# A change to a kernel

A Trainium2 kernel in Tile. Each change is traced through the code before it is run; then its result is given, and at the end why.

## The inputs

From the reference program:

~~~python
D_MODEL = 1024
BATCH = 1
SEQ = 256
DEPTH = 1
D_MIX = D_MODEL
N_ATTN_HEADS = 8
ATTN_HEAD_DIM = 64
D_ATTN = N_ATTN_HEADS * ATTN_HEAD_DIM
D_POOL = D_MIX - D_ATTN
POOL_WINDOWS = (2, 4, 8, 16)
N_POOL_GROUPS = len(POOL_WINDOWS)
POOL_GROUP_DIM = D_POOL // N_POOL_GROUPS
D_IN = 3 * D_ATTN + D_POOL
MOBA_BLOCK = 256
MOBA_TOPK = 3
Q_CHUNK = 32
N_MEM = 256
XA_HEADS = 4
XA_HEAD_DIM = D_MODEL // XA_HEADS
D_FF = 2816
MACARON_WEIGHT = 0.5
RMS_EPS = 1e-6
kernel_name = "hybrid_moba_pool_macaron_block"
_drawn_inputs = setup_inputs
def setup_inputs(seed: int = 0) -> dict:
    key = jax.random.key(seed)
    ks = jax.random.split(key, 24)
    def nrm(k, shape, fan_in):
        return jax.random.normal(k, shape, jnp.float32) * fan_in ** -0.5
    def gain(k, shape):
        return 1.0 + 0.1 * jax.random.normal(k, shape, jnp.float32)
    L = DEPTH
    return {
        "x": jax.random.normal(ks[0], (BATCH, SEQ, D_MODEL), jnp.float32),
        "mem": jax.random.normal(ks[1], (BATCH, N_MEM, D_MODEL), jnp.float32),
        "ffn1_pre_g": gain(ks[2], (L, D_MODEL)),
        "ffn1_w_gate": nrm(ks[3], (L, D_MODEL, D_FF), D_MODEL),
        "ffn1_w_up": nrm(ks[4], (L, D_MODEL, D_FF), D_MODEL),
        "ffn1_w_down": nrm(ks[5], (L, D_FF, D_MODEL), D_FF),
        "ffn1_post_g": gain(ks[6], (L, D_MODEL)),
        "mix_pre_g": gain(ks[7], (L, D_MODEL)),
        "w_in": nrm(ks[8], (L, D_MODEL, D_IN), D_MODEL),
        "pool_w": nrm(ks[9], (L, N_POOL_GROUPS, POOL_GROUP_DIM, POOL_GROUP_DIM), POOL_GROUP_DIM),
        "pool_scale": gain(ks[10], (L, D_POOL)),
        "w_out": nrm(ks[11], (L, D_MIX, D_MODEL), D_MIX),
        "mix_post_g": gain(ks[12], (L, D_MODEL)),
        "xa_pre_g": gain(ks[13], (L, D_MODEL)),
        "mem_g": gain(ks[14], (L, D_MODEL)),
        "xa_wq": nrm(ks[15], (L, D_MODEL, XA_HEADS * XA_HEAD_DIM), D_MODEL),
        "xa_wkv": nrm(ks[16], (L, D_MODEL, 2 * XA_HEADS * XA_HEAD_DIM), D_MODEL),
        "xa_wo": nrm(ks[17], (L, XA_HEADS * XA_HEAD_DIM, D_MODEL), XA_HEADS * XA_HEAD_DIM),
        "xa_post_g": gain(ks[18], (L, D_MODEL)),
        "ffn2_pre_g": gain(ks[19], (L, D_MODEL)),
        "ffn2_w_gate": nrm(ks[20], (L, D_MODEL, D_FF), D_MODEL),
        "ffn2_w_up": nrm(ks[21], (L, D_MODEL, D_FF), D_MODEL),
        "ffn2_w_down": nrm(ks[22], (L, D_FF, D_MODEL), D_FF),
        "ffn2_post_g": gain(ks[23], (L, D_MODEL)),
    }
def setup_inputs(seed=0):
    import zlib
    import numpy as np
    out = dict(_drawn_inputs(seed))
    spreads = {}
    factors = {}
    for name, (base, spread) in spreads.items():
        noise = np.random.default_rng([zlib.crc32(name.encode()), seed]).standard_normal(out[name].shape)
        drawn = base * np.exp(spread * noise) if base else spread * noise
        out[name] = __import__('jax').numpy.asarray(drawn.astype(out[name].dtype))
    for name, factor in factors.items():
        out[name] = (out[name] * factor).astype(out[name].dtype)
    return out
~~~

## The kernel

This version passes the check below. Parts that the changes do not touch are left out, as marked.

~~~python
import numpy as np
import concourse.bass as bass
import concourse.bacc as bacc
import concourse.tile as tile
from concourse import mybir
from concourse.bass_utils import run_bass_kernel_spmd
F32 = mybir.dt.float32
F32R = mybir.dt.float32r
AF = mybir.ActivationFunctionType
ALU = mybir.AluOpType
AX = mybir.AxisListType
PSUM = bass.MemoryType.PSUM
P = 128
D = 1024
S = 256
ND = D // P
NF = 2816 // P
HEADS = 8
XH = 4
WINDOWS = (2, 4, 8, 16)
EPS = 1e-6
NEG = -1e30
PAD = 16
# ... lines 24 to 30 stand in the diff
    def __init__(self):
        self.steps, self.tiles = [], []
    def add(self, run, tiles=()):
        self.steps.append(run)
        self.tiles.extend(tiles)
class Weights:
    def __init__(self, nc, pools, dram, tiles):
        self.nc, self.pools, self.dram = nc, pools, dram
        self.tiles = tiles
        self.n_units = len(tiles) // UNIT
        self.made, self.pos = 0, 0
        self.raw, self.split = {}, {}
        self.later = []
        self.pace = []
    def _load(self, u, n=2):
        if u >= self.n_units or u in self.raw:
            return
        n = min(n, self.n_units - u)
        t = self.pools["raw"].tile([P, 2, UNIT * P], F32, name="wraw")
        self.nc.sync.dma_start(t[:, :n, :], self.dram[u:u + n].rearrange("u p n -> p u n"))
        for i in range(n):
            self.raw[u + i] = t[:, i, :]
    def _make(self, u, engine=None):
        self._load(u)
        raw = self.raw[u]
        hi = self.pools["hi"].tile([P, UNIT * P], F32R, name="whi")
        lo = self.pools["lo"].tile([P, UNIT * P], F32R, name="wlo")
        if engine is None:
            ffn = self.tiles[u * UNIT][0].startswith("ffn")
            engine = "dve" if ffn or u % 3 else "pool"
        eng = self.nc.gpsimd if engine == "pool" else self.nc.vector
        self.nc.scalar.copy(hi, raw)
        eng.tensor_tensor(lo, raw, hi.bitcast(F32), op=ALU.subtract)
# ... lines 64 to 71 stand in the diff
            raw = pair[:, u % 2, :]
# ... lines 73 to 89 stand in the diff
        while self.later:
            self.later.pop(0)()
    def get(self, n=1):
        u, i = divmod(self.pos, UNIT)
        if i == 0:
            ahead, engine = self.pace.pop(0) if self.pace else (LEAD, None)
            while self.made <= min(u + ahead, self.n_units - 1):
                self._make(self.made, engine)
                self.made += 1
            now, self.later = self.later, []
            for run in now:
                run()
        self.pos += n
        assert i + n <= UNIT
        hi, lo = self.split[u]
        s = slice(i * P, (i + n) * P)
        return hi[:, s], lo[:, s]
def build(nc, io, tiles_only=False):
    pr = Program()
    st = {}
    def small(name="sm"):
        return st["psm"].tile([P, 512], F32, name=name, tag="sm")
    def accum():
        return st["pacc"].tile([P, 512], F32, name="acc")
    def tmp(shape, name, **kw):
        return st["tmp"].tile(shape, F32, name=name, **kw)
    def keep(shape, name):
        return st["keep"].tile(shape, F32, name=name)
    def xsplit():
        return st["xs"].tile([P, ND, 2 * S], F32R, name="xs")
    def gain(name, c):
        j = GAINS.index(name) * ND + c
        return st["gain"][:, j:j + 1]
    def half_gain(c):
        return st["half"][:, c:c + 1]
    def defer(run):
        st["w"].defer(run)
    def table(func):
        pr.add(lambda: st["tc"].keep_in_program_order(nc.scalar.preload_act_table(func)))
    def product(o, w, X, first, last):
        hi, lo = w
        nc.tensor.matmul(o, lo, X[:, :S], start=first, stop=False, skip_group_check=True)
        nc.tensor.matmul(o, hi, X[:, :S], start=False, stop=False, skip_group_check=True)
# ... lines 133 to 141 stand in the diff
        nc.vector.scalar_tensor_tensor(X[:, k, S:], src, g, X[:, k, :S].bitcast(F32),
                                       op0=ALU.mult, op1=ALU.subtract)
    def split_plain(X, k, src, eng=nc and nc.vector):
        nc.scalar.copy(X[:, k, :S], src)
        eng.tensor_tensor(X[:, k, S:], src, X[:, k, :S].bitcast(F32), op=ALU.subtract)
    def chunk(name, X, nk, col, evac, alloc=accum):
        def run():
            ps = alloc()[:, :S]
            for k in range(nk):
                product(ps, st["w"].get(), st[X][:, k, :], k == 0, k == nk - 1)
            evac(ps)
        pr.add(run, [(name, k * P, col) for k in range(nk)])
    def pair(name, X, cols, done, between=None, alloc=accum):
        names = [name] * 2 if isinstance(name, str) else name
        box = []
        def half(s):
            def run():
                if s == 0:
                    box.append(alloc())
                for k in range(ND):
                    product(halves(box[0])[s], st["w"].get(), st[X][:, k, :], s == k == 0, k == ND - 1)
                if s:
                    done(box[0])
            return run
        for s in range(2):
            pr.add(half(s), [(names[s], k * P, cols[s]) for k in range(ND)])
            if between and not s:
                between()
    def group(name, X, cols, done, before=None, hi_first=False):
        def run():
            ps = [accum() for _ in range(2)]
            o = [h for p in ps for h in halves(p)]
            def by_lo(ws, k, first):
                for i, (hi, lo) in enumerate(ws):
                    nc.tensor.matmul(o[i], lo, st[X][:, k, :S], start=first and i % 2 == 0,
                                     stop=k == ND - 1 and hi_first, skip_group_check=True)
            def by_hi(ws, k, first):
                for i, (hi, lo) in enumerate(ws):
                    nc.tensor.matmul(o[i], hi, st[X][:, k, :S], start=first and i % 2 == 0,
                                     stop=False, skip_group_check=True)
                    nc.tensor.matmul(o[i], hi, st[X][:, k, S:], start=False,
                                     stop=k == ND - 1 and not hi_first, skip_group_check=True)
            steps = (by_hi, by_lo) if hi_first else (by_lo, by_hi)
            for k in range(ND):
                if before:
                    before(k)
                ws = [st["w"].get() for _ in cols]
                for i, by in enumerate(steps):
                    by(ws, k, k == i == 0)
            done(ps)
        names = [name] * len(cols) if isinstance(name, str) else name
        pr.add(run, [(n, k * P, c) for k in range(ND) for n, c in zip(names, cols)])
    def rows(name, X, c0, done):
        box = []
        def step(q):
            def run():
                if q == 0:
                    box.extend([accum(), accum()])
                for k in (2 * q, 2 * q + 1):
                    hi, lo = st["w"].get(4)
                    for t in range(2):
                        a = st[X][:, k, t * P:(t + 1) * P]
                        b = st[X][:, k, S + t * P:S + (t + 1) * P]
                        nc.tensor.matmul(box[t], a, hi, start=k == 0, stop=False)
                        nc.tensor.matmul(box[t], a, lo, start=False, stop=False)
                        nc.tensor.matmul(box[t], b, hi, start=False, stop=k == ND - 1)
                if q == 3:
                    done(box)
# ... lines 210 to 232 stand in the diff
        for t in range(2):
# ... lines 234 to 269 stand in the diff
        w = st["w"].get(UNIT)
        for t in range(2):
            for d in HALVES:
                row_product(X, st["acc"], k, first, False, t, d, w)
# ... lines 274 to 292 stand in the diff
        nc.scalar.activation(s[:, 5:6], s[:, last:last + 1], AF.Sqrt, bias=s[:, 4:5], scale=1.0 / D)
        nc.vector.reciprocal(s[:, 6:7], s[:, 5:6])
        return s[:, 6:7]
    def quarter(i):
        return slice(i * S, (i + 1) * S)
    def row_add(t, d, r):
        x = st["xt"][:, t, d]
        nc.vector.scalar_tensor_tensor(x, st["ys"][:, t, d], r, x, op0=ALU.mult, op1=ALU.add)
    def x_turn(t, chunks, alloc):
        ps = alloc()
# ... lines 303 to 323 stand in the diff
            nc.scalar.activation(st[nxt][:, c, t * P:(t + 1) * P], st["turned", t, c], AF.Copy, scale=gain(pre, c))
        def x_lo(t, c):
            X = st[nxt]
            nc.vector.scalar_tensor_tensor(X[:, c, S + t * P:S + (t + 1) * P], st["turned", t, c], gain(pre, c),
                                           X[:, c, t * P:(t + 1) * P].bitcast(F32), op0=ALU.mult, op1=ALU.subtract)
        def products():
            st["w"].pace = [(LEAD, None)] * (LATE - 1) + [(LEAD - 1, None)]
            ws = [st["w"].get(UNIT) for _ in ks]
            st["w"].flush()
            st["ys"] = keep([P, 2, D], "y")
            r = row_root(row_sums(parts, ks, ws, 0, factor))
            st[nxt] = xsplit()
            st["xsum"] = tmp([P, 2, 2], "xsum")
            for d in HALVES:
                row_add(0, d, r)
            box["sums"] = row_sums(parts, ks, ws, 1, factor)
            x_turn(0, range(4), small)
            x_turn(0, range(4, 8), small)
        def middle():
            r = box["r"] = row_root(box["sums"])
            if not fillers:
                x_hi(0, 0)
                row_add(1, slice(0, P), r)
                x_hi(0, 1)
                return
            for c in range(ND):
# ... lines 350 to 355 left out
            def run():
                cs = range(4 * i, 4 * i + 4)
                x_turn(1, cs, accum)
                if i == 0:
                    for c in range(4, 8):
                        x_lo(0, c)
                for c in cs:
                    x_hi(1, c)
                    x_lo(1, c)
            return run
        def ahead():
            r = box["r"]
            x_turn(1, (0,), accum)
            row_add(1, slice(P, S), r)
# ... lines 370 to 377 left out
        def before(j):
# ... lines 379 to 381 left out
                st["w"].pace = [(2, "dve"), (2, "pool"), (2, "dve"), (3, "dve"), (3, None), (3, None)]
            if j % 2 == 1 and j < 7 and not fillers:
                c = j + 1
                x_turn(1, (c, c + 1), accum)
                for k in (c, c + 1):
                    x_hi(0, k)
                    x_hi(1, k)
                if c < 6:
                    row_add(1, quarter(c // 2 + 1), box["r"])
                for k in (c, c + 1):
# ... lines 392 to 398 stand in the diff
            pr.add(*f)
            pr.add(turned(i))
        if not fillers:
# ... lines 402 to 448 stand in the diff
            def half(s):
                def run():
                    ps = (accum, small)[s]()
                    for k in range(ND):
                        hi, lo = st["w"].get()
                        x = st[X][:, k, :]
# ... lines 455 to 501 stand in the diff
    def last_rows(parts, ks, weights):
        def run():
            ws = [st["w"].get(UNIT) for _ in ks]
            st["w"].flush()
            ys = st["ys"] = keep([P, 2, D], "y")
            for t in range(2):
                r = row_root(row_sums(parts, ks, ws, t, 0.5))
                for i in range(4):
                    d = quarter(i)
                    o, x = ys[:, t, d], st["xt"][:, t, d]
                    if i == 3:
                        nc.scalar.activation(o, o, AF.Copy, scale=r)
                        nc.gpsimd.tensor_tensor(o, o, x, op=ALU.add)
                    else:
                        nc.vector.scalar_tensor_tensor(o, o, r, x, op0=ALU.mult, op1=ALU.add)
                for a, b in ((0, 256), (256, 512), (512, 1024)):
                    nc.sync.dma_start(io["out"][t * P:(t + 1) * P, a:b], ys[:, t, a:b])
        pr.add(run, weights)
    def self_scores(c):
        ps = [small("sc"), small("sc")]
        for lo, n, m in ((P, S, 0), (0, P, S)):
            for h in range(2):
                o = 64 * h
                q, k = st["qk"][o:o + 64, c, lo:lo + P], st["qk"][o:o + 64, 4 + c, :n]
# ... lines 526 to 528 left out
    def self_softmax(h, ps):
        slope = 2.0 ** (-8.0 * (h + 1) / HEADS)
        s = st["ps"][:, h, :]
        nc.vector.scalar_tensor_tensor(s, ps[:, :3 * P], 0.125 / slope, st["bias"], op0=ALU.mult, op1=ALU.add)
        m = st["mid"].tile([P, 8], F32, name="mx", bufs=8)
        nc.vector.tensor_reduce(m[:, 0:1], s[:, :S], axis=AX.X, op=ALU.max)
        nc.vector.tensor_reduce(m[:, 1:2], s[:, S:], axis=AX.X, op=ALU.max)
        nc.vector.tensor_scalar(m[:, 2:4], m[:, 0:2], -slope, None, op0=ALU.mult)
        nc.scalar.activation(s[:, :S], s[:, :S], AF.Exp, bias=m[:, 2:3], scale=slope, accum_out=m[:, 4:5])
        nc.scalar.activation(s[:, S:], s[:, S:], AF.Exp, bias=m[:, 3:4], scale=slope, accum_out=m[:, 5:6])
        def finish():
            nc.vector.reciprocal(m[:, 6:8], m[:, 4:6])
            nc.vector.tensor_scalar(s[:, :S], s[:, :S], m[:, 6:7], None, op0=ALU.mult)
            nc.gpsimd.tensor_tensor(s[:, S:], s[:, S:], m[:, 7:8].to_broadcast([P, P]), op=ALU.mult)
        defer(finish)
    def self_turn(h, alloc=small):
        s = st["ps"][:, h, :]
        pt = alloc()
        nc.tensor.transpose(pt[:, :P], s[:, S:], st["ident"])
        nc.tensor.transpose(pt[:, P:S], s[:, :P], st["ident"])
        nc.tensor.transpose(pt[:, S:S + P], s[:, P:S], st["ident"])
        nc.scalar.copy(s, pt[:, :3 * P])
    def self_values(c):
        po, v = small("po"), st["v"]
        for h in (2 * c, 2 * c + 1):
            o, s = 64 * (h % 2), st["ps"][:, h, :]
            nc.tensor.matmul(po[o:o + 64, :S], v[:, 0, h * 64:(h + 1) * 64], s[:, :S], start=True, stop=False,
                             skip_group_check=True)
            nc.tensor.matmul(po[o:o + 64, P:S], v[:, 1, h * 64:(h + 1) * 64], s[:, S:], start=False, stop=True,
                             skip_group_check=True)
# ... lines 559 to 565 left out
    def pool_windows(g):
# ... lines 567 to 572 left out
        while w < WINDOWS[g]:
            b = st["self"].tile([P, W], F32, name="win", bufs=2)
            last = 2 * w == WINDOWS[g]
            if not last:
                nc.gpsimd.tensor_copy(b[:, :w], cur[:, :w])
            lo = PAD if last else w
# ... lines 579 to 585 left out
        nc.tensor.matmul(po[:, :S], st["poolw"][:, g, :], st["dlt", g], start=True, stop=True)
        X, sc = st["xs_mixo"], st["half"][:, g:g + 1]
# ... lines 588 to 590 left out
    def xa_scores(h):
        q, k = st["xs_q"], st["xk"]
        ps = small("xsc")
        for t in range(2):
            o = ps[:, t * S:(t + 1) * S]
            for c in (2 * h, 2 * h + 1):
                hi, lo = q[:, c, t * P:(t + 1) * P], q[:, c, S + t * P:S + (t + 1) * P]
# ... lines 598 to 606 left out
        for t in range(2):
            nc.scalar.activation(s[:, t, :], ps[:, t * S:(t + 1) * S], AF.Exp, bias=m[:, 2 + t:3 + t],
                                 scale=st["rq"][:, t:t + 1], accum_out=m[:, 4 + t:5 + t])
        def finish():
            nc.vector.reciprocal(m[:, 6:8], m[:, 4:6])
            for t in range(2):
                nc.vector.tensor_scalar(s[:, t, :], s[:, t, :], m[:, 6 + t:7 + t], None, op0=ALU.mult)
        defer(finish)
    def xa_turn(h):
# ... lines 616 to 621 left out
        X = st["xs_pt"][:, 2 * h:2 * h + 2, :]
# ... lines 623 to 625 left out
    def xa_values(h):
        X = st["xs_xao"]
        vh, vl = st["xvh"], st["xvl"]
        po = accum()
        for e in range(2):
            o = po[:, e * S:(e + 1) * S]
            for mt in range(2):
                c = slice((2 * h + e) * P, (2 * h + e + 1) * P)
# ... lines 634 to 638 left out
        hi, lo = X[:, 2 * h:2 * h + 2, :S], X[:, 2 * h:2 * h + 2, S:]
        nc.scalar.copy(hi, po)
        nc.vector.tensor_tensor(lo, po, hi.bitcast(F32), op=ALU.subtract)
    def seam(on):
        pr.add(("seam", on))
    def side(func, *args):
        pr.add(lambda: func(*args))
    def collect(emit, *args, **kw):
        held = pr.steps, pr.tiles
        pr.steps, pr.tiles = [], []
        emit(*args, **kw)
        (run,), t = pr.steps, pr.tiles
        pr.steps, pr.tiles = held
        return run, t
    def v_done(ps):
        for t in range(2):
            nc.scalar.activation(st["v"][:, t, :], ps[t], AF.Copy, scale=st["rx"][:, t:t + 1])
    def xv_done(off):
        def done(ps):
            for t in range(2):
                hi, lo = st["xvh"][:, t, off:off + 512], st["xvl"][:, t, off:off + 512]
                nc.scalar.copy(hi, ps[t])
                nc.vector.tensor_tensor(lo, ps[t], hi.bitcast(F32), op=ALU.subtract)
        return done
    def split_pair(X, c, ps):
        ps = ps.rearrange("p (i s) -> p i s", i=2)
        hi, lo = X[:, c:c + 2, :S], X[:, c:c + 2, S:]
        nc.scalar.copy(hi, ps)
        nc.vector.tensor_tensor(lo, ps, hi.bitcast(F32), op=ALU.subtract)
# ... lines 668 to 694 stand in the diff
        st["qk"] = st["self"].tile([P, ND, S], F32, name="qk")
        st["v"] = st["self"].tile([P, 2, 512], F32, name="v")
    waiting = []
    def k_out(c):
        return lambda ps: waiting.append(lambda: split_pair(st["xk"], c, ps))
    def k_flush():
        while waiting:
            waiting.pop(0)()
    def collect(emit, *args, **kw):
        held = pr.steps, pr.tiles
        out = []
        add = pr.add
        pr.add = lambda run, tiles=(): out.append((run, tiles))
        emit(*args, **kw)
        pr.add = add
        return out
    K = [collect(pair, "xa_wkv", "xs_mem", [c * P, (c + 1) * P], k_out(c)) for c in range(0, ND, 2)]
    V = [s for half in range(2)
         for s in rows("xa_wkv", "xs_mem", D + 512 * half, xv_done(512 * half))]
    vv = rows("w_in", "xs_mix", D, v_done)
    def fill(q):
        pr.add(*q.pop(0))
    def fill_pair():
        for run in K.pop(0):
            pr.add(*run)
    def from_ffn1(parts, ks, weights):
        def to_mid():
# ... lines 722 to 728 stand in the diff
    pr.add(("open", "self"))
    pr.add(enter_self)
    side(post_load, 1)
    held = {}
    group("w_in", "xs_mix", [c * P for c in range(4)], lambda ps: held.update(q=ps), before=run)
    seam(False)
    pair("w_in", "xs_mix", [15 * P, 14 * P], lambda ps: (pool_in(3)(halves(ps)[0]), pool_in(2)(halves(ps)[1])),
         lambda: side(x_root))
    table(AF.Exp)
    side(x_spread)
    def q_out():
        pool_windows(3)
        pool_windows(2)
        for i, ps in enumerate(held["q"]):
            scaled_pair("qk", 2 * i, ps)
    def enter_mix():
        st["xs_mixo"] = xsplit()
        st["ps"] = st["mid"].tile([P, HEADS, 3 * P], F32, name="ps")
# ... lines 747 to 783 left out
        pr.add(lambda k=k, j=j: row_step(st["xs_mixo"], k, j == 0), w_out(k))
# ... lines 785 to 790 left out
    run = row_end(lambda k: st["xs_mixo"][:, k:k + 1, :], ks, [t for k in ks for t in w_out(k)], 1.0,
                  "xs_xa", "xa_pre_g", K.pop(0))
# ... lines 793 to 803 left out
        for i, ps in enumerate(held["q"]):
            split_pair(st["xs_q"], 2 * i, ps)
    def xq_root():
        x_root()
        rq = st["rq"] = keep([P, 2], "rq")
        nc.vector.tensor_scalar(rq, st["rx"], 1.0 / 16, None, op0=ALU.mult)
# ... lines 810 to 818 left out
    def enter_pt():
        st["xs_pt"] = xsplit()
# ... lines 821 to 837 left out
    table(AF.Sqrt)
    pr.add(lambda: st.update(xs_xao=xsplit()))
    for h in range(XH):
        side(xa_values, h)
    pr.add(row_acc)
    def wo(k):
        return [("xa_wo", k * P, c * P) for c in range(ND)]
    for k in range(ND - LATE):
        pr.add(lambda k=k: row_step(st["xs_xao"], k, k == 0), wo(k))
    seam(True)
    ks = list(range(ND - LATE, ND))
    run = row_end(lambda k: st["xs_xao"][:, k:k + 1, :], ks, [t for k in ks for t in wo(k)], 1.0,
                  "xs_ffn2", "ffn2_pre_g", [])
# ... lines 851 to 857 stand in the diff
        with (tc.tile_pool(name="keep", bufs=1) as kp,
              tc.tile_pool(name="raw", bufs=3) as raw,
              tc.tile_pool(name="hi", bufs=LEAD + 2) as hi,
              tc.tile_pool(name="lo", bufs=LEAD + 2) as lo,
              tc.tile_pool(name="xs", bufs=3) as xs,
              tc.tile_pool(name="tmp", bufs=2) as tp,
              tc.tile_pool(name="psm", bufs=2, space=PSUM) as psm,
              tc.tile_pool(name="pacc", bufs=6, space=PSUM) as pacc,
              tc.manual_schedule(engines={mybir.EngineType.PE})):
            st.update(tc=tc, keep=kp, xs=xs, tmp=tp, psm=psm, pacc=pacc)
# ... lines 868 to 875 stand in the diff
            st["bias"] = st["const"][:, P:4 * P]
            st["rcnt"] = st["const"][:, 4 * P:].rearrange("p (g t) -> p g t", g=4)
            st["poolw"] = keep([P, 4, P], "poolw")
            st["w"] = Weights(nc, dict(raw=raw, hi=hi, lo=lo), io["w"], pr.tiles)
            area = {}
            for step in pr.steps:
                if not isinstance(step, tuple):
# ... lines 883 to 888 stand in the diff
                    else:
                        region.__exit__(None, None, None)
                    continue
                what, name = step
                if what == "close":
                    area.pop(name).__exit__(None, None, None)
                    continue
                area[name] = tc.tile_pool(name=name, bufs=1)
                st[name] = area[name].__enter__()
            area.pop("ffn").__exit__(None, None, None)
    return pr.tiles
def constants():
    i = np.arange(P)[:, None]
    k = np.arange(S)[None, :]
    ident = np.eye(P, dtype=np.float32)
    far = np.where(k <= i + P, k - (i + P), NEG)
    near = np.where(k[:, :P] <= i, k[:, :P] - i, NEG)
    t = np.arange(PAD)
    cnt = np.stack([w / np.minimum(t + 1, w) for w in WINDOWS]).reshape(1, -1)
    return np.concatenate([ident, far, near, np.broadcast_to(cnt, (P, 4 * PAD))], axis=1).astype(np.float32)
def kernel(**inputs):
# ... lines 910 to 915 stand in the diff
    w = np.empty((units, P, UNIT * P), np.float32)
    for j, (name, r, c) in enumerate(tiles):
        u, i = divmod(j, UNIT)
        w[u, :, i * P:(i + 1) * P] = a[name][0, r:r + P, c:c + P]
    gains = np.zeros((P, len(GAINS) * ND), np.float32)
    for j, n in enumerate(GAINS):
        v = a[n][0].reshape(-1, P).T
        gains[:, j * ND:j * ND + v.shape[1]] = v
# ... lines 924 to 933 stand in the diff
    nc = bacc.Bacc("TRN2", target_bir_lowering=False, num_devices=1)
    io = {n: nc.dram_tensor(n, v.shape, mybir.dt.from_np(v.dtype), kind="ExternalInput").ap()
          for n, v in arrays.items()}
    io["out"] = nc.dram_tensor("out_0_dram", (S, D), F32, kind="ExternalOutput").ap()
    build(nc, io)
    res = run_bass_kernel_spmd(nc, [arrays], core_ids=[0])
    return res.results[0]["out_0_dram"].reshape(1, S, D)
~~~

## The check

Each version is built for the chip and then run in the instruction-level simulator with its race detector on. The run must end, and the outputs must be finite and agree with the reference within bounds. A version can fail by a data race, a semaphore race, a deadlock, NaN or inf, wrong values, a read of memory that it has not written, or a refusal by the build. The simulator fills memory that was never written with NaN and refuses most reads of bytes that still belong to an earlier tile. Tile gives a tile its slot at its first write; tiles of one tag take their slots in the order in which the code first writes them, while other ready work may be reordered; a deadlock over slots is found when the kernel is built. The race detector takes semaphore waits and drains, with what follows from them, as order. Queue order serves between TensorE's matmuls and transposes, except in the row-tile case below; on another engine it does not order a compute instruction's write after an earlier compute instruction's read, whatever the distance. It also counts as data races, when nothing orders them, two engines on one PSUM bank and 32-partition quadrant, reads included; two matmuls from different row tiles of one tiling mode into one bank and quadrant; and two Pool instructions in which different Q7 cores both read or both write the same 16 partitions, the cores being counted from each operand's start partition. A wait on an engine's compute instruction covers its earlier compute instructions. Most reads of SBUF or PSUM bytes last written under another tensor's name are refused, padding included.

## Change 1, to the kernel above

~~~diff
--- before.py
+++ after.py
@@ -24,7 +24,7 @@
 UNIT = 8
 LEAD = 4
 LATE = 3
-LAG = 3
+LAG = 4
 GAINS = ("ffn1_pre_g", "mix_pre_g", "xa_pre_g", "mem_g", "ffn2_pre_g", "pool_scale")
 POSTS = ("ffn1_post_g", "mix_post_g", "xa_post_g", "ffn2_post_g")
 class Program:
@@ -64,8 +64,9 @@
         self.split[u] = (hi, lo)
         self._load(u + 1)
         self._load(u + 2)
-    def open_in_parts(self, n_units, each):
+    def open_in_parts(self, n_units, load, split):
         h = UNIT * P // 2
+        steps = []
         for u in range(n_units):
             if u % 2 == 0:
                 pair = self.pools["raw"].tile([P, 2, UNIT * P], F32, name="wraw")
@@ -73,17 +74,24 @@
             hi = self.pools["hi"].tile([P, UNIT * P], F32R, name="whi")
             lo = self.pools["lo"].tile([P, UNIT * P], F32R, name="wlo")
             for i in range(2):
-                each(2 * u + i)
                 n = 2 if u == i == 0 else 1
-                for j in range(n):
-                    s = slice(i * h + j * h // n, i * h + (j + 1) * h // n)
+                parts = [slice(i * h + j * h // n, i * h + (j + 1) * h // n) for j in range(n)]
+                load(2 * u + i)
+                for s in parts:
                     self.nc.sync.dma_start(raw[:, s], self.dram[u, :, s])
-                    self.nc.scalar.copy(hi[:, s], raw[:, s])
-                    self.nc.vector.tensor_tensor(lo[:, s], raw[:, s], hi[:, s].bitcast(F32), op=ALU.subtract)
+                steps.append((raw, hi, lo, parts))
             self.raw[u], self.split[u] = raw, (hi, lo)
         self.made = n_units
         self._load(n_units, 1)
         self._load(n_units + 1, 1)
+        for c, (raw, hi, lo, parts) in enumerate(steps):
+            hi_x, lo_x = split(c)
+            hi_x()
+            for s in parts:
+                self.nc.scalar.copy(hi[:, s], raw[:, s])
+            lo_x()
+            for s in parts:
+                self.nc.vector.tensor_tensor(lo[:, s], raw[:, s], hi[:, s].bitcast(F32), op=ALU.subtract)
     def defer(self, run):
         self.later.append(run)
     def flush(self):
@@ -133,9 +141,6 @@
         nc.tensor.matmul(o, hi, X[:, S:], start=False, stop=last, skip_group_check=True)
     def halves(ps):
         return [ps[:, :S], ps[:, S:]]
-    def split_scaled(X, k, src, g):
-        split_hi(X, k, src, g)
-        split_lo(X, k, src, g)
     def split_hi(X, k, src, g):
         nc.scalar.activation(X[:, k, :S], src, AF.Copy, scale=g)
     def split_lo(X, k, src, g):
@@ -210,23 +215,12 @@
             return run
         return [(step(q), [(name, k * P, c0 + c * P) for k in (2 * q, 2 * q + 1) for c in range(4)])
                 for q in range(4)]
-    def sq_add(acc, src, first, later=True):
-        if first:
-            nc.scalar.activation(acc, src, AF.Square)
-        else:
-            t = tmp([P, S], "sq")
-            nc.scalar.activation(t, src, AF.Square)
-            nc.gpsimd.tensor_tensor(acc, acc, t, op=ALU.add)
-    def rms_sum(pc, a, first, last):
-        for t in range(2):
-            nc.tensor.matmul(pc[:, t:t + 1], a[:, t * P:(t + 1) * P], st["one"],
-                             start=first and t == 0, stop=last, skip_group_check=True)
-    def rms_root(pc, name):
-        s = tmp([P, 2], "rs")
-        nc.scalar.activation(s, pc[:, :2], AF.Sqrt, bias=st["eps"], scale=1.0 / D)
-        r = keep([P, 2], "rc" + name)
-        nc.vector.reciprocal(r, s)
-        st["r" + name] = r
+    def sums_root(sums, name):
+        s = tmp([P, 4], "rs")
+        nc.vector.tensor_reduce(s[:, :2], sums, axis=AX.X, op=ALU.add)
+        nc.scalar.activation(s[:, 2:], s[:, :2], AF.Sqrt, bias=st["eps"], scale=1.0 / D)
+        r = st["r" + name] = keep([P, 2], "rc" + name)
+        nc.vector.reciprocal(r, s[:, 2:])
     def rms_spread(name):
         pb = small("pb")
         r = st["r" + name]
@@ -234,36 +228,15 @@
             nc.tensor.matmul(pb[:, t * P:(t + 1) * P], r[:, t:t + 1].to_broadcast([P, P]), st["ident"],
                              start=True, stop=True)
         return pb
-    def wide_sum(a):
-        ps = st["wide"] = small("wide")
-        nc.tensor.matmul(ps[:, :S], st["ones"], a, start=True, stop=True)
-        t = st["wide"] = tmp([P, S], "sq")
-        nc.scalar.activation(t, ps[:, :S], AF.Sqrt, bias=st["eps"], scale=1.0 / D)
-    def wide_root():
-        rB = st["rBx"] = keep([P, S], "rBx")
-        nc.vector.reciprocal(rB, st["wide"])
-    def pre_root(acc, name):
-        def run():
-            pc = small("pc")
-            rms_sum(pc, st[acc], True, True)
-            rms_root(pc, name)
-        pr.add(run)
-    def pre_spread(name):
-        def run():
-            pb = rms_spread(name)
-            rB = st["rB" + name] = keep([P, S], "rB" + name)
-            nc.scalar.copy(rB, pb[:, :S])
-        pr.add(run)
     def row_product(X, acc, k, first, last, t, d, w):
         a = X[:, k, t * P:(t + 1) * P]
         b = X[:, k, S + t * P:S + (t + 1) * P]
         hi, lo = w[0][:, d], w[1][:, d]
-        o = acc[t][d.start // 512][:, d.start % 512:d.start % 512 + d.stop - d.start]
+        o = acc[t][d.start // 512]
         nc.tensor.matmul(o, a, hi, start=first, stop=False, skip_group_check=True)
         nc.tensor.matmul(o, a, lo, start=False, stop=False, skip_group_check=True)
         nc.tensor.matmul(o, b, hi, start=False, stop=last, skip_group_check=True)
     HALVES = [slice(0, 512), slice(512, 1024)]
-    ENDS = [HALVES, [slice(0, 512), slice(512, 768), slice(768, 1024)]]
     def row_acc():
         st["acc"] = [[accum() for _ in HALVES] for _ in range(2)]
     def row_step(X, k, first):
@@ -274,19 +247,16 @@
     def row_sums(parts, ks, ws, t, factor):
         ys = st["ys"]
         s = tmp([P, 8], "fs")
-        last = len(ENDS[t]) - 1
-        for i, d in enumerate(ENDS[t]):
+        last = len(HALVES) - 1
+        for i, d in enumerate(HALVES):
             for j, (k, w) in enumerate(zip(ks, ws)):
                 row_product(parts(k), st["acc"], 0, False, j == len(ks) - 1, t, d, w)
-            a = st["acc"][t][d.start // 512][:, d.start % 512:d.start % 512 + d.stop - d.start]
-            q = tmp([P, 512], "gu", bufs=4)
-            nc.scalar.activation(q[:, :d.stop - d.start], a, AF.Square, accum_out=s[:, i:i + 1])
+            a = st["acc"][t][i]
+            q = tmp([P, 512], "q")
+            nc.scalar.activation(q, a, AF.Square, accum_out=s[:, i:i + 1])
             nc.vector.scalar_tensor_tensor(ys[:, t, d], a, factor, st["post"][:, d], op0=ALU.mult, op1=ALU.mult)
             if i == 0:
                 nc.vector.tensor_scalar(s[:, 4:5], s[:, 0:1], 1.0 / D, EPS, op0=ALU.mult, op1=ALU.add)
-            elif i < last:
-                nc.vector.scalar_tensor_tensor(s[:, 4:5], s[:, i:i + 1], 1.0 / D, s[:, 4:5],
-                                               op0=ALU.mult, op1=ALU.add)
         return s, last
     def row_root(sums):
         s, last = sums
@@ -303,21 +273,15 @@
         for i, c in enumerate(chunks):
             nc.tensor.transpose(ps[:, i * P:(i + 1) * P], st["xt"][:, t, c * P:(c + 1) * P], st["ident"])
             st["turned", t, c] = ps[:, i * P:(i + 1) * P]
-    def x_square(t, half):
-        q = tmp([P, 512], "gu", bufs=4)
-        nc.scalar.activation(q, st["xt"][:, t, half * 512:(half + 1) * 512], AF.Square,
-                             accum_out=st["xsum"][:, t, half:half + 1])
     def x_root():
-        s = tmp([P, 2], "rs")
-        nc.vector.tensor_reduce(s, st["xsum"], axis=AX.X, op=ALU.add)
-        rms_root(s, "x")
+        sums_root(st["xsum"], "x")
     def x_spread():
         pb = rms_spread("x")
         rB = st["rBx"] = keep([P, S], "rBx")
         nc.scalar.copy(rB, pb[:, :S])
     def post_load(i):
         st["post"] = keep([P, D], "post")
-        nc.gpsimd.dma_start(st["post"], io["post"][i:i + 1, :].to_broadcast([P, D]))
+        sp(st["post"], io["post"][i:i + 1, :].to_broadcast([P, D]))
     def row_end(parts, ks, weights, factor, nxt, pre, fillers):
         box = {}
         def x_hi(t, c):
@@ -392,7 +356,7 @@
                     x_lo(0, k)
                     x_lo(1, k)
             if j in (2, 4, 6, 7):
-                x_square(*{2: (0, 0), 4: (0, 1), 6: (1, 0), 7: (1, 1)}[j])
+                rows_square(st["xt"], st["xsum"], {2: 0, 4: 1, 6: 2, 7: 3}[j])
         pr.add(products, weights)
         pr.add(middle)
         for i, f in enumerate(fillers):
@@ -402,47 +366,69 @@
             pr.add(ahead)
         return before
     def start():
-        nc.gpsimd.memset(st["ones"], 1.0)
+        X = st["xs_ffn1"] = xsplit()
+        st["xf"] = keep([P, ND, S], "y")
+        nc.scalar.dma_start(st["gain"], io["gain"])
+        nc.scalar.dma_start(st["xf"][:, 0, :], io["x"][:, 0, :])
         nc.gpsimd.memset(st["eps"], EPS)
         nc.scalar.preload_act_table(AF.Sqrt)
-        warm = tmp([P, S], "cmb", bufs=2)
+        warm = tmp([P, S], "cmb")
         nc.vector.memset(warm, 0.0)
         ps = small("warm")
         for _ in range(4):
             nc.tensor.matmul(ps[:, :S], warm[:, :P], warm, start=True, stop=True)
-        X = st["xs_ffn1"] = xsplit()
-        st["xacc"] = keep([P, S], "xacc")
-        st["xf"] = keep([P, ND, S], "y")
-        def each(c):
-            nc.sync.dma_start(st["xf"][:, c, :], io["x"][:, c, :])
-            if c == 0:
-                nc.sync.dma_start(st["gain"], io["gain"])
-            split_scaled(X, c, st["xf"][:, c, :], gain("ffn1_pre_g", c))
-        st["w"].open_in_parts(ND // 2, each)
-        nc.gpsimd.dma_start(st["ident"], io["const"][:, :P])
+        def load(c):
+            if c:
+                nc.sync.dma_start(st["xf"][:, c, :], io["x"][:, c, :])
+        def split(c):
+            g = gain("ffn1_pre_g", c)
+            return lambda: split_hi(X, c, st["xf"][:, c, :], g), lambda: split_lo(X, c, st["xf"][:, c, :], g)
+        st["w"].open_in_parts(ND // 2, load, split)
+        nc.scalar.dma_start(st["xt"], io["xt"])
         for g, w in enumerate(WINDOWS):
             nc.vector.tensor_scalar(st["half"][:, g:g + 1], gain("pool_scale", g), 1.0 / w, None, op0=ALU.mult)
+    def sp(out, src):
+        dma = nc.sync.dma_start(out, src)
+        if not st["fixed"]:
+            st["tc"].keep_in_program_order(dma)
+    def rows_square(src, sums, i):
+        t, half = divmod(i, 2)
+        q = tmp([P, 512], "q")
+        nc.scalar.activation(q, src[:, t, half * 512:(half + 1) * 512], AF.Square,
+                             accum_out=sums[:, t, half:half + 1])
     def x_squares():
-        for c in range(ND):
-            sq_add(st["xacc"], st["xf"][:, c, :], c == 0)
+        st["xsum"] = tmp([P, 2, 2], "xsum")
+        for i in range(4):
+            rows_square(st["xt"], st["xsum"], i)
+    def const_load():
+        sp(st["const"], io["const"])
+    def mem_rows():
+        m = st["m"] = keep([P, 2, D], "y")
+        sp(m, io["memt"])
+    def mem_squares():
+        st["tc"].keep_in_program_order(nc.scalar.preload_act_table(AF.Sqrt))
+        st["msum"] = tmp([P, 2, 2], "msum", bufs=1)
+        for i in range(4):
+            rows_square(st["m"], st["msum"], i)
+        sums_root(st["msum"], "mem")
+        st["tc"].keep_in_program_order(nc.scalar.preload_act_table(AF.Silu))
+    def mem_spread():
+        pb = rms_spread("mem")
+        rB = st["rBmem"] = keep([P, S], "rBmem")
+        nc.scalar.copy(rB, pb[:, :S])
     def mem_load():
         m = st["m"] = keep([P, ND, S], "y")
-        nc.sync.dma_start(m, io["mem"])
-        nc.sync.dma_start(st["const"][:, P:], io["const"][:, P:])
-        nc.sync.dma_start(st["poolw"], io["poolw"])
-        nc.sync.dma_start(st["xt"], io["xt"])
+        sp(m, io["mem"])
+        sp(st["poolw"], io["poolw"])
         post_load(0)
-        st["macc"] = keep([P, S], "xacc")
-    def mem_square(c):
-        sq_add(st["macc"], st["m"][:, c, :], c == 0)
     def mem_chunk(c):
         if c == 0:
             st["xs_mem"] = xsplit()
-        t = tmp([P, S], "sq")
+        t = tmp([P, S], "cmb")
         nc.vector.scalar_tensor_tensor(t, st["m"][:, c, :], gain("mem_g", c), st["rBmem"],
                                        op0=ALU.mult, op1=ALU.mult)
         split_plain(st["xs_mem"], c, t)
-    def ffn(n, X, before, root, aside, last):
+    def ffn(n, X, before, aside, last):
         wg, wu, wd = (f"ffn{n}_w_{s}" for s in ("gate", "up", "down"))
         def gate_up(f, done):
             box = []
@@ -455,47 +441,52 @@
                         nc.tensor.matmul(ps[:, S:], lo, x[:, :S], start=k == 0, stop=False, skip_group_check=True)
                         nc.tensor.matmul(ps, hi, x, start=False, stop=k == ND - 1, skip_group_check=True)
                     if s == 0:
-                        box.append(tmp([P, 2, S], "gu", bufs=4))
-                    c = tmp([P, S], "cmb", bufs=2)
+                        box.append(st["ffn"].tile([P, 2, S], F32, name="gu", bufs=6))
+                    c = tmp([P, S], "cmb")
                     nc.scalar.copy(c, ps[:, S:])
                     nc.vector.tensor_tensor(box[0][:, s, :], ps[:, :S], c, op=ALU.add)
                     if s:
                         done(box[0])
                 return run
             return [(half(s), [(w, k * P, f * P) for k in range(ND)]) for s, w in enumerate((wg, wu))]
-        def finish(f, ps):
-            t = tmp([P, 2, S], "gu", bufs=4) if f < 2 else ps
+        def finish(f, t):
+            src = t
             if f < 2:
-                ps = ps.rearrange("p (i s) -> p i s", i=2)
-            nc.vector.tensor_tensor(t, ps, st["rBx"][:, None, :].to_broadcast([P, 2, S]), op=ALU.mult)
+                t = st["ffn"].tile([P, 2, S], F32, name="gu", bufs=6)
+                src = src.rearrange("p (i s) -> p i s", i=2)
+            nc.vector.tensor_tensor(t, src, st["rBx"][:, None, :].to_broadcast([P, 2, S]), op=ALU.mult)
             def rest():
                 nc.scalar.activation(t[:, 0, :], t[:, 0, :], AF.Silu)
                 nc.vector.tensor_tensor(t[:, 0, :], t[:, 0, :], t[:, 1, :], op=ALU.mult)
-                h = st["h", f] = st["ffn"].tile([P, 1, 2 * S], F32R, name="h", bufs=LAG + 2)
+                h = st["h", f] = st["ffn"].tile([P, 1, 2 * S], F32R, name="h", bufs=LAG + 4)
                 split_plain(h, 0, t[:, 0, :])
             defer(rest)
-        held = {}
-        group([wg, wu] * 2, X, [0, 0, P, P], held.setdefault("open", []).extend, before=before, hi_first=n == 1)
-        if n == 2:
-            seam(False)
-        gate, up = gate_up(2, held["open"].append)
-        pr.add(*gate)
-        pr.add(root)
-        pr.add(*up)
-        if n == 2:
-            side(x_spread)
-        for f in range(3, NF):
-            gate, up = gate_up(f, lambda t, f=f: finish(f, t))
+        early = []
+        def opened():
+            x_spread()
+            for f, t in enumerate(early):
+                finish(f, t)
+        def down(k):
+            if k == 0:
+                pr.add(row_acc)
+            pr.add(lambda: row_step(st["h", k], 0, k == 0), [(wd, k * P, c * P) for c in range(ND)])
+        group([wg, wu] * 2, X, [0, 0, P, P], early.extend, before=before, hi_first=n == 1)
+        seam(False)
+        if n == 1:
+            side(x_squares)
+        for f in range(2, NF):
+            gate, up = gate_up(f, early.append if f < 4 else lambda t, f=f: finish(f, t))
             pr.add(*gate)
             if f == 3:
-                side(lambda: [finish(i, p) for i, p in enumerate(held["open"])])
+                side(x_root)
+            if f == 4:
+                side(opened)
             pr.add(*up)
             for run in aside.get(f, ()):
                 pr.add(run)
-            k = f - LAG
-            if k == 0:
-                pr.add(row_acc)
-            pr.add(lambda k=k: row_step(st["h", k], 0, k == 0), [(wd, k * P, c * P) for c in range(ND)])
+            for k in {2: [], 3: [], 4: [], 5: [0], 6: [1, 2], 7: [3]}.get(f, [f - LAG]):
+                down(k)
+        down(NF - LATE - 1)
         ks = list(range(NF - LATE, NF))
         side(lambda: st["w"].defer(lambda: nc.scalar.preload_act_table(AF.Sqrt)))
         return last(lambda k: st["h", k], ks, [(wd, k * P, c * P) for k in ks for c in range(ND)])
@@ -668,27 +659,12 @@
     def scaled_pair(dst, c, ps):
         nc.vector.tensor_tensor(st[dst][:, c:c + 2, :], ps.rearrange("p (i s) -> p i s", i=2),
                                 st["rBx"][:, None, :].to_broadcast([P, 2, S]), op=ALU.mult)
+    seam(True)
     pr.add(start)
     pr.add(("open", "ffn"))
-    aside = {4: [mem_load], 10: [lambda: mem_root_table()], 11: [lambda: pr_spread_mem()]}
+    aside = {2: [const_load], 4: [mem_rows], 8: [mem_squares], 9: [mem_spread, mem_load]}
     for c in range(ND):
-        aside.setdefault(6 + c // 2, []).append(lambda c=c: mem_square(c))
         aside.setdefault(12 + c, []).append(lambda c=c: mem_chunk(c))
-    def mem_root_table():
-        def run():
-            st["tc"].keep_in_program_order(nc.scalar.preload_act_table(AF.Sqrt))
-            pc = small("pc")
-            rms_sum(pc, st["macc"], True, True)
-            rms_root(pc, "mem")
-            st["tc"].keep_in_program_order(nc.scalar.preload_act_table(AF.Silu))
-        run()
-    def pr_spread_mem():
-        pb = rms_spread("mem")
-        rB = st["rBmem"] = keep([P, S], "rBmem")
-        nc.scalar.copy(rB, pb[:, :S])
-    def x_wide():
-        wide_sum(st["xacc"])
-        wide_root()
     def enter():
         st["xk"] = st["mid"].tile([P, ND, 2 * S], F32R, name="xk")
     def enter_self():
@@ -722,7 +698,7 @@
             pass
         seam(True)
         return row_end(parts, ks, weights, 0.5, "xs_mix", "mix_pre_g", K.pop(0))
-    run = ffn(1, "xs_ffn1", lambda j: x_squares() if j == 4 else None, x_wide, aside, from_ffn1)
+    run = ffn(1, "xs_ffn1", None, aside, from_ffn1)
     pr.add(("close", "ffn"))
     pr.add(("open", "mid"))
     pr.add(enter)
@@ -851,7 +827,7 @@
     pr.add(("close", "xa"))
     pr.add(("close", "mid"))
     pr.add(("open", "ffn"))
-    ffn(2, "xs_ffn2", run, x_root, {6: [lambda: post_load(3)]}, last_rows)
+    ffn(2, "xs_ffn2", run, {6: [lambda: post_load(3)]}, last_rows)
     if tiles_only:
         return pr.tiles
     with tile.TileContext(nc) as tc:
@@ -868,8 +844,6 @@
             st["xt"] = keep([P, 2, D], "xt")
             st["gain"] = keep([P, len(GAINS) * ND], "gain")
             st["half"] = keep([P, 4], "half")
-            st["ones"] = keep([P, P], "ones")
-            st["one"] = st["ones"][:, :1]
             st["eps"] = keep([P, 1], "eps")
             st["const"] = keep([P, 4 * P + 4 * PAD], "const")
             st["ident"] = st["const"][:, :P]
@@ -883,6 +857,7 @@
                     step()
                     continue
                 if step[0] == "seam":
+                    st["fixed"] = step[1]
                     if step[1]:
                         region = tc.manual_schedule()
                         region.__enter__()
@@ -910,6 +885,8 @@
     a = {n: np.asarray(v) for n, v in inputs.items()}
     def features_first(m):
         return np.ascontiguousarray(m[0].T.reshape(ND, P, S).transpose(1, 0, 2))
+    def tokens_first(m):
+        return np.ascontiguousarray(m[0].reshape(2, P, D).transpose(1, 0, 2))
     tiles = build(None, None, tiles_only=True)
     units = len(tiles) // UNIT
     assert units * UNIT == len(tiles)
@@ -924,10 +901,11 @@
     arrays = dict(
         x=features_first(a["x"]),
         mem=features_first(a["mem"]),
+        memt=tokens_first(a["mem"]),
         gain=gains,
         poolw=np.ascontiguousarray(a["pool_w"][0].transpose(1, 0, 2)),
         const=constants(),
-        xt=np.ascontiguousarray(a["x"][0].reshape(2, P, D).transpose(1, 0, 2)),
+        xt=tokens_first(a["x"]),
         post=np.concatenate([a[n] for n in POSTS], axis=0),
         w=w,
     )
~~~

### Trace

**Step 1. Hunks in order.**
- `LAG` 3 to 4: only the `h` lag and its buffer count are printed as users.
- `open_in_parts`: all DMAs first (tag `wraw`, 3 slots), then the splits into `whi`/`wlo` (6 slots).
- `split_scaled` goes.
- The matmul-based sums go; `sums_root` is new (tag `rs`, now [P,4]).
- `wide_*`, `pre_*` and `ENDS` go; `row_product` and `row_sums` use the 512-wide `HALVES`, tag `q`.
- `x_square` goes, replaced by `rows_square`; `post_load` moves to `sp` on the sync queue.
- `start`, `x_squares`, `const_load`, `mem_rows`, `mem_squares`, `mem_spread`, `mem_load` are new or rewritten; tag `y` gains a tenant.
- `ffn`: `gu` moves to pool `ffn` with 6 slots, `h` gets 8, and the down-projection schedule changes.
- A new `seam(True)` before `start`, `st["fixed"]`, the `ones` tile removed, and `memt` added.

**Step 2. Raw slots in `open_in_parts`.** `n_units` is 4, so `wraw` tile 1 holds units 0-1 and tile 2 units 2-3. `_load(4, 1)` takes tile 3. `_load(5, 1)` is tile 4 of a tag with `bufs=3`, and its DMA is coded before the copies that read tile 1. Is that a cycle?
The sync queue then holds: x and w parts, unit 4, unit 5. Only the last must wait, for the ACT copies and DVE subtracts of units 0 and 1. Those need `xf` chunks 0 to 3 and raw units 0 and 1, all earlier on the sync queue, plus `gain` and `xf[:, 0, :]` from the ACT queue, issued earlier in `start`. The splits never need unit 5.
So ACT and DVE run past the blocked DMA, tile 1 is released, and the DMA goes. Per engine the order has no cycle. If `manual_schedule()` fixed one order across all engines it would be one, but the outer call `engines={mybir.EngineType.PE}` shows that the construct is per engine.

**Step 3. Split indices.** `steps` gets one entry per (u, i), 8 in all, and `c = 2u + i`. For c=0, n=2 and the parts are 0:256 and 256:512. For c=1 the part is 512:1024; for c=7, u=3, 512:1024. `load(0)` skips because chunk 0 came on the scalar queue; chunks 1 to 7 come on sync. Every `xf` chunk has a writer. `hi_x` writes `X[:, c, :S]` before `lo_x` reads it. The closures are made in a call per c, so they bind their own c.

**Step 4. Following makes.** The first `get` in `group` makes unit 4 (`made` = 4, limit 4). `_load(5)` is present; `_load(6)` is raw tile 5, in tile 2's slot, whose readers are already coded. Unit 6 is made at u=2 and takes hi slot 0, last read by PE for k=0,1, earlier in PE order. No wait points backward.

**Step 5. Seams.** True before `start`, False after the first `group`, True in `from_ffn1`, False after the `w_in` group; later the printed True before the last `row_end` meets `seam(False)` in `ffn`. They alternate. `st["fixed"]` is set by the first step, before any `sp`. Pool `ffn` is opened before the first `gu` or `h`.

**Step 6. Tag `y`.** The tenants are `xf`, `memt` rows (f=4), `mem` (f=9), then `ys`. `xf` is now read only in `split`, since `x_squares` reads `xt`. `mem_squares` at f=8 reads the rows before `mem_load` replaces `st["m"]` at f=9, and `mem_chunk` at f=12 to 19 reads the features layout. The rows have shape [P,2,D], as `rows_square` indexes them; `tokens_first` gives `(P, 2, D)`. The `mem` DMA waiting for the slot depends on ACT squares, and the `memt` DMA on the reads of `xf` in `split`; these depend on earlier DMAs only.

**Step 7. Sums.** For i=0..3, `divmod(i, 2)` gives t and half; all four `xsum` entries are written by `accum_out`. `tensor_reduce` over X of [P,2,2] gives [P,2]. Token t*128+p sits on partition p, column t, the same layout `v_done` and `rms_spread` use for `rx`. `Sqrt` uses `eps`, memset in `start`. `row_end` also creates `xsum`, and j=2,4,6,7 fill indices 0 to 3 before `x_root` at f=3. `xq_root` still finds `st["rx"]`.

**Step 8. `ident`.** It is no longer loaded in `start`. Its first printed use is `rms_spread` in `opened`, inside f=4; `const_load` is coded after up of f=2 and writes the whole `const` tile. So the write precedes the read under the same name. `xt` is written by the ACT-queue DMA in `start`, before `x_squares`. `warm` is memset before its matmuls. Nothing printed still names `ones`; left-out lines cannot be checked.

**Step 9. `row_sums` arithmetic.** `last` = 1. `s[:, 4:5]` becomes s0/D + EPS, and `row_root` takes sqrt(s1/D + s4): the full sum. The ACT `Square` and DVE reads of one bank follow the last matmul of that bank; Tile serializes two engines on a bank.

**Step 10. Early gate/up.** `early` is [ps0, ps1, gu2, gu3]; `opened` enumerates 0 to 3 between gate 4 and up 4. For f<2, `src` is PSUM and a new `gu` is made; the second DVE input `rBx` is in SBUF, one PSUM input only. `gu` first writes: gu2, gu3, gu4, t0, t1, gu5 fill six slots; gu6 needs one of them free, and the `rest` of t0, t1, gu2 and gu3 ran at up 4's first `get`. PSUM: two opening banks plus gates 2, 3, 4 total five of six accumulators; `row_acc` comes at f=5, after the opening banks were read. From then four plus two rotating. The small tiles for `pb` rotate through two slots with evacuated ups.

**Step 11. Down schedule.** f=5 gives k=0, f=6 gives 1,2, f=7 gives 3, f=8 gives 4, f=21 gives 17; then `down(18)`, and `ks` is 19,20,21. All 22 appear once, and the tile list is built in the same calls. `h` values: the `get` in `down(0)` flushes h5, so h0..h5 are live, six of eight. At f=6, h1..h6. At f=21, h17..h21. `row_acc` precedes k=0, whose first flag is `k == 0`. `h` 0 exists since up 4.

**Step 12. Space.** `ffn` holds 12 KiB `gu` and 16 KiB `h`, against 10 KiB before; `tmp` loses 8 KiB of `gu` and 2 KiB of `sq`, and gains 4 KiB of `q`. A net growth of about 12 KiB falls in this phase, while `mid` holds `xk` 16 KiB and `ps` 12 KiB plus `self`. Printed items in the ffn phase come to 24 (raw) + 48 (hi, lo) + 48 (xs) + about 27 keep + 7 tmp + 28, some 182 KiB, below the roughly 208 KiB the Trainium skill's SBUF page calls usable.

**Step 13. Operands.** The broadcast `post` load moves from GpSimd to the sync queue; it is a plain fp32 copy with a repeated source, neither a cast nor an accumulate, and the DMA page ties only those (and irregular forms) to GpSimd. `keep_in_program_order` is applied to a sync DMA outside fixed regions; these DMAs wait on earlier work only.

**Step 14. Weighing.** No fault was found on the printed lines. The riskiest new access is the fourth `wraw` tile written before tile 1's readers in code; it closes because every DMA those readers need stands ahead of `self._load(n_units + 1, 1)`. A deadlock there is the remaining possible failure. The forecast is a pass.

Verdict before the run: it passes the check (chance of passing: 80 in 100).

### Result

The version passed the check. It also gave the right result on a Trainium2 chip.

## Why change 1 passed

A near version read memory that it had not written, or went out of bounds:

~~~text
RuntimeError: Attempt to read data for sbuf tensor const_85 (id: 10) accessed memory that's uninitialized
~~~

From that version to this one:

~~~diff
--- before.py
+++ after.py
@@ -401,8 +401,9 @@
         for i in range(4):
             rows_square(st["xt"], st["xsum"], i)
+    def const_load():
+        sp(st["const"], io["const"])
     def mem_rows():
         m = st["m"] = keep([P, 2, D], "y")
         sp(m, io["memt"])
-        sp(st["const"], io["const"])
     def mem_squares():
         st["tc"].keep_in_program_order(nc.scalar.preload_act_table(AF.Sqrt))
@@ -662,5 +663,5 @@
     pr.add(start)
     pr.add(("open", "ffn"))
-    aside = {4: [mem_rows], 8: [mem_squares], 9: [mem_spread, mem_load]}
+    aside = {2: [const_load], 4: [mem_rows], 8: [mem_squares], 9: [mem_spread, mem_load]}
     for c in range(ND):
         aside.setdefault(12 + c, []).append(lambda c=c: mem_chunk(c))
~~~

The change drops `nc.gpsimd.dma_start(st["ident"], io["const"][:, :P])` from `start` and moves the first reader of `ident` forward. `ident` is `st["const"][:, :P]`, and `rms_spread` takes it as a matmul operand. The first printed call is now `x_spread()` in `opened`, added at `if f == 4:` between gate 4 and up 4.

The `aside` runs of a given f are emitted after `pr.add(*up)`. `aside = {2: [const_load], ...` therefore puts `sp(st["const"], io["const"])` behind up 2, two f-steps ahead of that reader. Tile sees a write, then a read, and orders them.

The near version had the same DMA inside `mem_rows`, under key 4, hence after up 4 and after `opened`. A reader emitted before its only writer has nothing to wait for. The run ended with a read of uninitialized memory in `const_85`. The message does not name the reader; the matmul of `rms_spread` in `opened` is likely, being the only printed use of `const` before that load.

The rule, a written source before each read, comes from the code's order and the message. The kernel before the change was protected by the `ident` load in `start`. On a chip the near version was not run.

The trace in hindsight. The forecast was right. Step 8 decided it: `const_load` follows up 2, while the first printed use of `ident` lies inside f=4. Step 14 ranked the fourth `wraw` tile as the riskiest access; the near run broke on `const` instead.

Step 2 inferred the per-engine meaning of `manual_schedule()` from another call, a guess; the pass settles that no slot deadlock follows. Step 8 could not check left-out lines for uses of `ones`, and the alternation in step 5 partly rests on left-out seams; the build and run met no fault in either. The 182 KiB of step 12 was a rough sum, and the build found space.

To carry over. When a constant's early load is removed and its first reader moves forward, locate the new load and that reader in emitted order, including whether side work is emitted before or after the step it is keyed to.
